# A change to a kernel

A Trainium2 kernel in raw Bass. Each change is traced through the code before it is run; then its result is given, and at the end why.

## The inputs

From the reference program:

~~~python
D_MODEL = 1024
BATCH = 1
SEQ = 512
DEPTH = 1
CHUNK = 64
CONV_CH = D_MODEL
CONV_WIDTH = 31
SG_WIDTH = D_MODEL
SG_HEADS = 8
SG_HEAD_DIM = SG_WIDTH // SG_HEADS
SG_BLOCK = 128
N_GROUPS = 4
EXPERTS_PER_GROUP = 8
N_EXPERTS = N_GROUPS * EXPERTS_PER_GROUP
TOP_K = 2
D_EXPERT = D_MODEL // 2
EXPERT_BLOCK = 256
IN_COLS = 2 * CONV_CH + 2 * SG_WIDTH + 2 * D_MODEL
EPS = 1e-6
N_HEADS_A = 8
HEAD_DIM_A = 64
N_IDX_HEADS = 16
IDX_DIM = 64
TOPK_MAX = 256
N_HEADS_B = 8
QK_NOPE_DIM = 64
QK_ROPE_DIM = 32
V_DIM_B = 64
Q_LORA = 384
KV_LORA = 256
D_MIX = N_HEADS_A * HEAD_DIM_A + N_HEADS_B * V_DIM_B
D_FF = 2816
ROPE_THETA = 10000.0
Q_BLOCK = 128
PROJ_SIZES = (
    N_HEADS_A * HEAD_DIM_A,
    HEAD_DIM_A,
    HEAD_DIM_A,
    N_IDX_HEADS * IDX_DIM,
    IDX_DIM,
    N_IDX_HEADS,
    Q_LORA,
    KV_LORA,
    QK_ROPE_DIM,
)
D_PROJ = sum(PROJ_SIZES)
_drawn_inputs = setup_inputs
def setup_inputs(seed=0):
    out = dict(first_inputs(seed))
    for name, value in second_inputs(seed + 1).items():
        if name != "x":
            out[name + "_2"] = value
    return out
def setup_inputs(seed=0):
    import zlib
    import numpy as np
    out = dict(_drawn_inputs(seed))
    spreads = {}
    factors = {'conv_ln_g': 2.897,
     'sg_ln_g': 3.708,
     'sg_ln_b': 3.307,
     'b_sg': 4.55,
     'b_router_group': 3.818,
     'b_router_expert': 4.312,
     'g_q_lat_2': 5.801,
     'g_kv_lat_2': 3.269,
     'g_ffn2_2': 3.158}
    for name, (base, spread) in spreads.items():
        noise = np.random.default_rng([zlib.crc32(name.encode()), seed]).standard_normal(out[name].shape)
        drawn = base * np.exp(spread * noise) if base else spread * noise
        out[name] = __import__('jax').numpy.asarray(drawn.astype(out[name].dtype))
    for name, factor in factors.items():
        out[name] = (out[name] * factor).astype(out[name].dtype)
    return out
~~~

## The kernel

This version passes the check below. Parts that the changes do not touch are left out, as marked.

~~~python
from contextlib import ExitStack
import numpy as np
import concourse.bass as bass
from concourse import mybir
P = 128
T = 512
TT = T // P
D = 1024
KT = D // P
EPS = 1e-6
CONV_W = 31
PAD = CONV_W - 1
HEADS_SG = 8
DVE_CONV = 6
N_OWN = D // P - DVE_CONV
SG_CHUNK = 64
GROUPS, PER_GROUP = 4, 8
EXPERTS = GROUPS * PER_GROUP
D_EXP = 512
TOP = 2
CAP, CAP_BITS = 64, 6
PASSES = (TOP * T) // CAP + EXPERTS
FF = 2816
FT = FF // P
HALF = D // 2
HALF_T = T // 2
BIG = 1.0e5
NEG = -1.0e30
FAR = -3.0e38
MARK = -3.3e38
AWAY = 99.0
HA, HDA, HI, HB = 8, 64, 16, 8
NOPE, ROPE, VB = 64, 32, 64
QL, KVL = 384, 256
C_QA, C_KA, C_VA, C_QI = 0, 512, 576, 640
C_KI, C_WI, C_CQ, C_CKV, C_KR = 1664, 1728, 1744, 2128, 2384
NARROW = 384
TOPK = 128
RAW, SPLIT = 4, 2
WSLOTS = 3
CK, CN = 2, 512
F32 = mybir.dt.float32
F32R = mybir.dt.float32r
I32 = mybir.dt.int32
ALU = mybir.AluOpType
ACT = mybir.ActivationFunctionType
AX = mybir.AxisListType
C_IN, G_IN, N_IN = 0, 0, 12
C_SGO, G_SGO = 48, 12
C_CVO, G_CVO = 56, 14
C_WO, G_WO = 64, 16
C_UP = [72, 186]
G_UP = [18, 38]
N_UP = 11
C_DN = [116, 230]
G_DN = [29, 49]
C_MIX, G_MIX, N_MIX = 158, 31, 5
C_MO, G_MO = 178, 36
PRODUCTS = ("A11B11", "S3T3", "A12B21", "S2T2", "A22T4", "S1T1", "S4B22")
QUARTERS = {0: (0, 0), 2: (1, 0), 6: (1, 1)}
TERM_OF = {1: 0, 3: 1, 4: 2, 5: 3}
# ... lines 62 to 67 stand in the diff
K_CB = 640
K_IOTA = 1152
K_TOK = 1216
K_HALF = 1220
K_CA = 1224
K_SA, K_CBT, K_SB = K_CA + T, K_CA + 2 * T, K_CA + 3 * T
K_N = K_CA + 4 * T
K_Q = K_N
K_I2 = K_Q + P + 2 * T
K_ALL = K_I2 + T
def constants():
    c = np.zeros((P, K_ALL), np.float32)
    p = np.arange(P)
    c[:, K_ID:K_ID + P] = np.eye(P)
    c[:, K_ONE:K_ONE + P] = 1
    c[:, K_UP:K_UP + P] = p[:, None] < p[None, :]
    def rotation(starts, half):
        m = np.zeros((P, P), np.float32)
        for s in starts:
            for j in range(half):
                m[s + half + j, s + j] = -1
                m[s + j, s + half + j] = 1
        return m
    c[:, K_RA:K_RA + P] = rotation((0, HDA), HDA // 2)
    c[:, K_RB:K_RB + P] = rotation((NOPE,), ROPE // 2)
    c[:, K_CB + 384:K_CB + 512] = np.where(p[None, :] <= p[:, None], 0, NEG)
    c[:, K_IOTA:K_IOTA + 64] = np.arange(64)
    c[:, K_TOK:K_TOK + TT] = p[:, None] + P * np.arange(TT)
    c[:, K_HALF] = p // CAP
    def angles(dim):
        inv = np.float32(10000.0) ** (-np.arange(0, dim, 2, dtype=np.float32) / np.float32(dim))
        return np.arange(T, dtype=np.float32)[None, :] * inv.astype(np.float32)[:, None]
    a = angles(HDA)[p % (HDA // 2)]
    c[:, K_CA:K_CA + T], c[:, K_SA:K_SA + T] = np.cos(a), np.sin(a)
    b = angles(ROPE)[p % (ROPE // 2)]
    rope = ((p >= NOPE) & (p < NOPE + ROPE))[:, None]
    c[:, K_CBT:K_CBT + T] = np.where(rope, np.cos(b), 1)
    c[:, K_SB:K_SB + T] = np.where(rope, np.sin(b), 0)
    c[:, K_Q:K_Q + P] = rotation(range(0, P, ROPE), ROPE // 2)
    c[:, K_Q + P:K_Q + P + T], c[:, K_Q + P + T:K_I2] = np.cos(b), np.sin(b)
    c[:, K_I2:K_ALL] = 2 * np.arange(T)
    return c
def program(nc, A, out):
    with ExitStack() as ctx:
        def sb(name, n, dt=F32):
            return ctx.enter_context(nc.sbuf_tensor(name, [P, n], dt))
        def sem(name):
            return ctx.enter_context(nc.semaphore(name))
        NR = GROUPS + EXPERTS
        const = sb("const", K_N)
        vec = sb("vec", 432)
        wr_ = sb("w_router", KT * NR + NR)
        scatter_row = sb("scatter_row", PASSES + 4, I32)
        sched = sb("schedule", 2 * PASSES + 3 + EXPERTS, I32)
        e_int = sb("expert_of_pass", 2 * PASSES, I32)
        mix_gain = sb("mix_gain", 8)
        g_cur = [sb(f"gather_now{b}", 1, I32) for b in range(2)]
        s_cur = [sb(f"scatter_now{b}", 1, I32) for b in range(2)]
        pos_i = sb("slot_of_token", TT * TOP, I32)
        row_gain = sb("gathered_row_gain", 8)
        gather_row = sb("gather_row", PASSES + 4, I32)
        eps_t = sb("eps", 3)
        sb("up_to_a_boundary", 5)
        xT_ = sb("xT", KT * T)
        raw_ = sb("w_raw", RAW * CK * CN)
        with nc.sbuf_tensor("expert_down_third", [P, 2 * SPLIT * CK * CN], F32) as wd3_:
            pass
        whi_ = sb("w_hi", SPLIT * CK * CN, F32R)
        wlo_ = sb("w_lo", SPLIT * CK * CN, F32R)
        stat_mean = sb("stat_mean", T)
        stat_std = sb("stat_std", T)
        eps_col = eps_t[:, 0:1]
        sq_ = sb("sq", 2 * T)
        junk = sb("unused_squares", T)
        def tiles(t, n=T):
            return t[:, :].rearrange("p (k n) -> p k n", n=n)
        xT, sq = tiles(xT_), tiles(sq_)
        raw = raw_[:, :].rearrange("p (s k n) -> p s k n", s=RAW, k=CK)
        whi = whi_[:, :].rearrange("p (s k n) -> p s k n", s=SPLIT, k=CK)
        wlo = wlo_[:, :].rearrange("p (s k n) -> p s k n", s=SPLIT, k=CK)
# ... lines 148 to 172 left out
        with ExitStack() as c1:
# ... lines 174 to 178 left out
            with ExitStack() as c2:
                act_ = c2.enter_context(nc.sbuf_tensor("products", [P, FT * T], F32))
                s2_ = c2.enter_context(nc.sbuf_tensor("token_sums_2", [P, N_UP * HALF_T], F32))
                s4_ = c2.enter_context(nc.sbuf_tensor("token_sums_4", [P, N_UP * HALF_T], F32))
                dx_ = c2.enter_context(nc.sbuf_tensor("down_operands", [P, DSLOTS * 4 * HALF_T], F32R))
                s1_ = c2.enter_context(nc.sbuf_tensor("token_sums_1", [P, N_UP * HALF_T], F32))
# ... lines 185 to 202 left out
        dxh, dxl = (dx_[:, :].rearrange("p (s f k n) -> p s f k n", s=DSLOTS, f=2, k=CK)[:, :, f] for f in range(2))
# ... lines 204 to 251 left out
        w_lo = sem("w_lo_ready")
        w_used = sem("w_used")
# ... lines 254 to 301 left out
        def square(eng, src, gain=1.0):
            if cnt["sq_act"] >= 2:
                eng.wait_ge(sq_u, cnt["sq_act"] - 1)
            eng.activation(sq[:, cnt["sq_act"] % 2, :], src, ACT.Square, scale=gain).then_inc(sq_r, 1)
            cnt["sq_act"] += 1
        def squares(eng, src, tile_wait, n=KT, gain=None):
            for k in range(n):
                tile_wait(k)
                square(eng, src[:, k, :], 1.0 if gain is None else gain[:, k:k + 1])
# ... lines 311 to 328 left out
        def rows_ready(eng, stage, half, t):
            if stage % 2 and half and t != 1:
                eng.wait_ge(x1_r, rows_before(stage, 1) + (1 if t else 2))
            elif stage % 2 or t == TT - 1:
# ... lines 333 to 335 left out
        def turn_half(eng, bt, half, ready=None, ts=range(TT)):
            for t in ts:
                if ready is not None:
# ... lines 339 to 352 left out
        def square_row(eng, out, src, total):
            eng.wait_ge(rsq_r, cnt["rsq"])
            eng.activation(out, src, ACT.Square, accum_out=total).then_inc(rsq_r, 1)
# ... lines 356 to 395 left out
        def load_chunk(eng, c, slot, src, second=None, n2=0):
            if not isinstance(c, int) or c >= RAW:
                eng.wait_ge(w_lo, c - RAW + 1)
            if second is None:
                eng.dma_start(raw[:, slot, :, :], src).then_inc(w_raw[slot], 16)
            else:
                eng.dma_start(raw[:, slot, :, 0:CN // 2], src).then_inc(w_raw[slot], 16)
                eng.dma_start(raw[:, slot, :, CN // 2:CN], second).then_inc(w_raw2[slot], 16)
        def split_hi(eng, c0, k, i=0, step=0, up=None, n=CN):
            slot = (c0 + k) % RAW
            eng.wait_ge(w_raw[slot], 16 * ((c0 + k) // RAW + 1) + i * (16 * step // RAW))
            if up is not None:
                eng.wait_ge(w_raw2[slot], 16 * (up // RAW + 1) + i * (16 * step // RAW))
            if step or c0 + k >= SPLIT:
                eng.wait_ge(w_used, c0 + k - SPLIT + 1 + i * step)
            eng.activation(whi[:, (c0 + k) % SPLIT, :, 0:n], raw[:, slot, :, 0:n], ACT.Copy).then_inc(w_hi, 1)
        def split_lo(eng, c0, k, i=0, step=0, n=CN):
            slot, s = (c0 + k) % RAW, (c0 + k) % SPLIT
            eng.wait_ge(w_hi, c0 + k + 1 + i * step)
            eng.tensor_tensor(wlo[:, s, :, 0:n], raw[:, slot, :, 0:n], whi[:, s, :, 0:n].bitcast(F32),
                              ALU.subtract).then_inc(w_lo, 1)
# ... lines 417 to 420 left out
        def mul_chunk(eng, c0, k, g, kts, xh, xl, first, last, i=0, step=0, ms=range(4)):
            s = (c0 + k) % SPLIT
            eng.wait_ge(w_lo, c0 + k + 1 + i * step)
# ... lines 424 to 428 left out
            mm.then_inc(w_used, 1)
        def mul_group(eng, c0, g, xh, xl, i=0, step=0):
            if step or g >= 2:
                eng.wait_ge(evac[g % 2], seen(g) - 1 + i * (step // 8))
            for k in range(4):
                mul_chunk(eng, c0, k, g, (2 * k, 2 * k + 1), xh, xl, k == 0, k == 3, i, step)
        def mul_groups(eng, c0, g0, n, xh, xl):
# ... lines 436 to 439 left out
            if pairs - lo > 1:
                with eng.Fori(lo, pairs) as i:
# ... lines 442 to 456 left out
        def stat(o, t=None):
            return small[:, o:o + TT] if t is None else small[:, o + t:o + t + 1]
        def row(name, n):
            src = A[name]
            src = src.rearrange("o h q -> o (h q)") if len(src.shape) == 3 else src
            return src.to_broadcast([P, n])
        def x1_ready(eng, half, t):
            rows_ready(eng, 0, half, t)
        def sp_vectors(sp):
            for name, (o, n) in at.items():
                src = A[name]
                src = src.rearrange("(k p) -> k p", p=P) if len(src.shape) == 1 else \
                    src.rearrange("o (k p) -> (o k) p", p=P)
                sp.dma_start(vec_rows[o % P:o % P + n, o // P, :], src).then_inc(vec_in, 16)
# ... lines 471 to 530 left out
        def mul_rows(eng, c, g, kts, xh, xl, first, last):
            s = c % SPLIT
            eng.wait_ge(w_lo, c + 1)
# ... lines 534 to 542 left out
            mm.then_inc(w_used, 1)
        def pe_block1(pe):
# ... lines 545 to 577 left out
            def turn_rows(src, t):
                b = (4, 6, 0, 2)[t]
                for k in range(KT):
                    mm = pe.transpose(psum[:, b + k // 4, (k % 4) * P:(k % 4 + 1) * P], src[:, k, t * P:(t + 1) * P], ident)
# ... lines 582 to 611 left out
            def first_chunk():
                s = C_IN % SPLIT
                pe.wait_ge(w_lo, C_IN + 1)
# ... lines 615 to 619 left out
                mm.then_inc(w_used, 1)
# ... lines 621 to 691 left out
        def act_block1(act):
            def read_group(g):
                act.wait_ge(w_used, C_IN + 4 * g + 4)
# ... lines 695 to 721 left out
            def square_rows(src, i, mean, sum_):
# ... lines 723 to 725 left out
                act.activation(row_squares, src[:, t, :], ACT.Square, bias=stat(mean, t), accum_out=stat(sum_, t)).then_inc(
# ... lines 727 to 823 left out
        def dve_block1(dve):
# ... lines 825 to 845 left out
            def read_glu(g):
                dve.wait_ge(w_used, C_IN + 4 * g + 4)
# ... lines 848 to 853 left out
            done = [0]
            def convolve(n):
                for i in range(done[0], min(done[0] + n, KT * (CONV_W - 1))):
# ... lines 857 to 866 left out
                done[0] += n
# ... lines 868 to 895 left out
            def read_gated(g, name, gate_):
                dve.wait_ge(w_used, 4 * g + 4)
# ... lines 898 to 972 left out
        def residual_rows(dve, stage, half, used, scale=None, ts=range(TT)):
            g = ROWS_G[stage] + half
            for t in ts:
                if t < TT - 1:
                    dve.wait_ge(row_done, (TT - 1) * (stage + half) + stage // 2 + t + 1)
                else:
                    dve.wait_ge(w_used, used)
                rows = rows_tok[:, t, half * HALF:half * HALF + HALF]
                if scale is None:
# ... lines 982 to 986 left out
        moe = {n: sem("moe_" + n) for n in (
            "h_tok", "h_dram", "routed", "table",
            "tables", "x_t", "x", "gu", "act", "prod", "h_t", "h", "y", "pass", "done", "begun", "sums", "drained", "pair", "prepared", "hot", "spread", "gu_half")}
# ... lines 990 to 1036 left out
        def expert_rows(name, e, k):
            src = A[name].rearrange("o e (h p k) n -> (o e) p h k n", p=P, k=k)
            return src[e] if isinstance(e, int) else src[bass.ds(e, 1)].rearrange("o p h k n -> p (o h) k n")
        def load_gate_up(sp, e, b, hs=(0, 1)):
            for h in hs:
                landed = (w_gu, w_gu2)[h]
                for w, name in enumerate(("w_expert_gate", "w_expert_up")):
                    src = A[name].rearrange("o e (h p k) n -> (o e) h p k n", p=P, k=KT // 2)
                    src = src[e, h] if isinstance(e, int) else src[bass.ds(e, 1), h].rearrange("o p k n -> p (o k) n")
                    sp.dma_start(wgu[b][:, w, h * KT // 2:(h + 1) * KT // 2, :], src).then_inc(landed[b], 16)
# ... lines 1047 to 1057 left out
        def sp_moe(sp):
            sp.wait_ge(w_used, C_WO)
# ... lines 1060 to 1064 left out
            sp.wait_ge(w_used, C_WO + 8)
# ... lines 1066 to 1074 left out
            def end_of(i, b):
                o = S_END + WSLOTS * i + b
                place = sched[0:1, o:o + 1] if isinstance(i, int) else sched[0:1, bass.ds(o, 1)]
# ... lines 1078 to 1088 left out
            with sp.Fori(1, EXPERTS // WSLOTS) as i:
# ... lines 1090 to 1095 left out
            sp.wait_ge(moe["done"], 1)
# ... lines 1097 to 1103 left out
        def logits_part(pe, k):
            if k < 4:
                pe.wait_ge(xt_a, k + 1)
            elif k % 2 == 0:
# ... lines 1108 to 1116 left out
        def pe_moe(pe):
# ... lines 1118 to 1141 left out
            def turn(n, b):
                pe.wait_ge(gathered[b], 16 * (n // 2 + 1) if isinstance(n, int) else n * 8 + (16 - 8 * b))
                if not isinstance(n, int) or n >= 2:
# ... lines 1145 to 1148 left out
            def gate_up(n, b, w, halfway, turns):
                for k in range(KT):
                    if k == KT // 2:
                        if halfway is not None:
# ... lines 1153 to 1161 left out
            def down(n, b, w):
# ... lines 1163 to 1168 left out
            def turns_of(n):
                return pe.value_load(sched[0:1, n:n + 1] if isinstance(n, int) else sched[0:1, bass.ds(S_TURN + n, 1)],
                                     min_val=0, max_val=EXPERTS // WSLOTS)
            def slot_of(n):
                return pe.value_load(sched[0:1, S_SLOT + n:S_SLOT + n + 1] if isinstance(n, int)
# ... lines 1174 to 1193 left out
            def second_half(n, b):
                turns, slot = turns_of(n), slot_of(n)
                def down_of(w):
                    pe.wait_ge(w_dn[w], turns * 16 + 16)
                    down(n, b, w)
                pe.wait_ge(moe["h"], n + 1)
                if not isinstance(n, int) or n >= 2:
# ... lines 1201 to 1214 left out
            pe.sem_inc(moe["pass"], 1)
# ... lines 1216 to 1225 left out
            with pe.Fori(1, PASSES // 2) as i:
# ... lines 1227 to 1250 left out
        def act_moe(act):
# ... lines 1252 to 1267 left out
            def pass2(n, b):
                act.wait_ge(moe["gu"], n + 2)
                if not isinstance(n, int) or n >= 2:
# ... lines 1271 to 1279 left out
            with act.Fori(1, PASSES // 2) as i:
# ... lines 1281 to 1293 left out
        def dve_moe(dve):
            dve.wait_ge(tables_in, 48)
            dve.tensor_tensor(both_gains, gain_of("norm_final_g"), gain_of("g_ffn1_2"), ALU.mult).then_inc(gain_r, 1)
            dve.wait_ge(w_lo, C_WO + 8)
# ... lines 1298 to 1416 left out
            def weighted(n, b):
                dve.wait_ge(moe["pass"], n + 2)
                if not isinstance(n, int) or n >= 2:
                    dve.wait_ge(scattered[b], (n - b) * 8)
                w = row_weight[:, n:n + 1] if isinstance(n, int) else row_weight[:, bass.ds(n, 1)]
# ... lines 1422 to 1433 left out
            with dve.Fori(1, PASSES // 2) as i:
# ... lines 1435 to 1437 left out
            n = last_pair(dve)
            h_in(n, 0)
            product(n + 1, 1)
            dve.sem_inc(moe["drained"], 1)
            for t in range(TT):
                sum_rows(dve, t)
        def sum_rows(dve, t):
            dve.wait_ge(y_in[t], 16)
            dve.tensor_tensor(rows_tok[:, t, :], y_tok[:, t, 0, :], rows_tok[:, t, :], ALU.add).then_inc(moe["pair"], 1)
            dve.wait_ge(moe["pair"], 2 * t + 1)
            dve.tensor_tensor(rows_tok[:, t, :], y_tok[:, t, 1, :], rows_tok[:, t, :], ALU.add).then_inc(moe["pair"], 1)
        def sum_last(dve, t):
            dve.wait_ge(moe["spread"], t + 1)
            dve.wait_ge(moe["pair"], 2 * t + 2)
            b = (4 + 2 * t) % 8
            if t < TT - 1:
                dve.tensor_tensor(rows_tok[:, t, :], psum[:, b:b + 2, :].rearrange("p b n -> p (b n)"), rows_tok[:, t, :],
                                  ALU.add).then_inc(moe["sums"], 1)
                return
            for q in range(2):
                cols = slice(q * T, q * T + T)
                dve.tensor_tensor(rows_tok[:, t, cols], psum[:, b + q, :], rows_tok[:, t, cols], ALU.add).then_inc(
                    moe["sums"], 1)
        def pool_moe(pool):
            pool.wait_ge(lg_u, KT)
            pool.memset(ar1[:, 24576:25600], 0.0).then_inc(idx_r, 1)
            pool.wait_ge(moe["tables"], 1)
            pool.wait_ge(moe["h_dram"], 16 * TT)
            def gather(n, b):
                if not isinstance(n, int) or n >= 2:
                    pool.wait_ge(moe["x_t"], n - 1)
                if isinstance(n, int) and n < 2:
                    now = gather_row[:, n:n + 1]
                    pool.sem_inc(idx_r, 1)
                else:
                    g = gather_row[:, n:n + 1] if isinstance(n, int) else gather_row[:, bass.ds(n, 1)]
                    now = g_cur[b][:, 0:1]
                    pool.tensor_copy(g_cur[b][:, :], g).then_inc(idx_r, 1)
                    pool.wait_ge(idx_r, 4 if isinstance(n, int) and n == 2 else 2 * n - 1)
                pool.sem_inc(moe["begun"], 1)
                pool.indirect_dma_start(xg[b], None, h_dram[:, :], bass.IndirectOffsetOnAxis(ap=now, axis=0),
                                        bounds_check=2 * T - 1, oob_is_err=False).then_inc(gathered[b], 16)
            def scatter(n, b):
                s = scatter_row[:, n:n + 1] if isinstance(n, int) else scatter_row[:, bass.ds(n, 1)]
                if not isinstance(n, int) or n >= 2:
                    pool.wait_ge(scattered[b], (n - b) * 8)
                pool.tensor_copy(s_cur[b][:, :], s).then_inc(idx_r, 1)
                pool.wait_ge(idx_r, 2 * n + 6)
                pool.wait_ge(moe["y"], n + 1)
                pool.sem_inc(moe["begun"], 1)
                pool.indirect_dma_start(y_dram[:, :], bass.IndirectOffsetOnAxis(ap=s_cur[b][:, 0:1], axis=0), y_row[b], None,
                                        bounds_check=2 * TOP * T - 1, oob_is_err=False).then_inc(scattered[b], 16)
            pool.wait_ge(moe["prepared"], 64)
            pool.wait_ge(idx_r, 1)
            gather(0, 0)
            gather(1, 1)
            gather(2, 0)
            pool.wait_ge(moe["tables"], 2)
            def two(i):
                for b in range(2):
                    gather(2 * i + 3 + b, 1 - b)
                    scatter(2 * i + b, b)
            two(0)
            total = pool.value_load(sched[0:1, S_END + EXPERTS - 1:S_END + EXPERTS], min_val=EXPERTS, max_val=PASSES)
            with pool.Fori(1, PASSES // 2) as i:
                with pool.If(i * 2 + 2 < total):
                    two(i)
            n = last_pair(pool)
            for b in range(2):
                pool.wait_ge(scattered[b], n * 8)
                pool.wait_ge(gathered[b], n * 8 + (32 - 16 * b))
            pool.sem_inc(moe["done"], 1)
            pool.wait_ge(moe["prepared"], 80)
            for b in range(2):
                pool.tensor_copy(token_col[:, b:b + 1], gather_row[:, bass.ds(n + b, 1)]).then_inc(idx_r, 1)
                pool.wait_ge(idx_r, 2 * n + 5 + 2 * b)
                pool.sem_inc(moe["begun"], 1)
                pool.tensor_scalar(hot_of[b], junk[:, :], const[:, K_HALF:K_HALF + 1], token_col[:, b:b + 1], ALU.add,
                                   ALU.is_equal).then_inc(idx_r, 1)
            pool.wait_ge(idx_r, 2 * n + 8)
            pool.sem_inc(moe["hot"], 2)
        fgate_r = sem("ffn_gate_ready")
        sums_r = sem("token_sums_ready")
        terms_r = [sem(f"weight_terms_ready{j}") for j in range(2)]
        terms = [[nc.dram_tensor(f"weight_terms{j}{n}", (P, N_UP, CN), F32, kind="Internal").ap() for n in range(4)]
                 for j in range(2)]
        dx_hi = sem("down_operand_hi_ready")
        dx_lo = sem("down_operand_lo_ready")
        first_kept = sem("down_first_product_kept")
        joined = sem("down_sums_joined")
        fscaled_r = sem("ffn_gate_scaled")
        fprod_r = sem("ffn_products_scaled")
        diag = ar3[:, 24576:25088]
        kept = sq_[:, :].rearrange("p (t n) -> p t n", t=2)
        row_junk = ar3[:, 8192:9216]
        over_root = stat_std[:, :].unsqueeze(1).to_broadcast([P, 2, T])
        def pair_size(m):
            return min(CK, N_UP - CK * m)
        def down_weights(j):
            return A[f"w{j + 1}_down_2"].rearrange("o (k e p) n -> p e (o k) n", e=2, p=P)
        def weight_quarter(down, m, e, half):
            return down[:, e, CK * m:CK * m + pair_size(m), half * CN:half * CN + CN]
        def term(j, n, m):
            return terms[j][n][:, CK * m:CK * m + pair_size(m), :]
        def weights_of(down, j, prod, m):
            if prod in QUARTERS:
                return weight_quarter(down, m, *QUARTERS[prod])
            return term(j, TERM_OF[prod], m)
        def raw_of_down(j, x):
            return raw[:, (C_DN[j] + x) % RAW, 0:pair_size(x % N_CH), :]
        def operand_of(x):
            prod, m = x // N_CH, x % N_CH
            ks, first, second = slice(CK * m, CK * m + pair_size(m)), slice(0, HALF_T), slice(HALF_T, T)
            return (act[:, ks, 0, first], act[:, ks, 0, second], act[:, ks, 1, first], s2[:, ks, :],
                    act[:, ks, 1, second], s1[:, ks, :], s4[:, ks, :])[prod]
        def down_slots(x):
            s, n = x % DSLOTS, pair_size(x % N_CH)
            third = hlo_[:, 4 * T:8 * T].rearrange("p (f k n) -> p f k n", f=2, k=CK)
            high, low = (whi[:, s], wlo[:, s]) if s < SPLIT else (third[:, 0], third[:, 1])
            return high[:, 0:n, :], low[:, 0:n, :], dxh[:, s, 0:n, :], dxl[:, s, 0:n, :]
        def sp_ffn(sp, j):
            gate = A[f"w{j + 1}_gate_2"].rearrange("o (k p) n -> p (o k) n", p=P)
            up = A[f"w{j + 1}_up_2"].rearrange("o (k p) n -> p (o k) n", p=P)
            down = A[f"w{j + 1}_down_2"].rearrange("o (k p) n -> p (o k) n", p=P)
            H = CN // 2
            def load_group(g, i=0, ks=range(4)):
                c = (g + 2 * i) * H
                cols = slice(c, c + H) if isinstance(c, int) else bass.ds(c, H)
                for k in ks:
                    load_chunk(sp, C_UP[j] + 4 * g + k + 8 * i, (C_UP[j] + k) % RAW, gate[:, 2 * k:2 * k + 2, cols],
                               up[:, 2 * k:2 * k + 2, cols])
            if j == 0:
                sp.wait_ge(moe["drained"], 1)
                load_group(0, ks=(0,))
                sp.wait_ge(moe["spread"], 1)
                load_group(0, ks=(1,))
                sp.wait_ge(moe["spread"], TT)
                load_group(0, ks=(2, 3))
                load_group(1)
            with sp.Fori(1 - j, N_UP // 2) as i:
                for g in range(2):
                    load_group(g, i)
            load_group(N_UP - 1)
            down = down_weights(j)
            sp.wait_ge(terms_r[j], TERMS)
            for x in range(N_DN):
                prod, m = x // N_CH, x % N_CH
                sp.wait_ge(w_lo, C_DN[j] + x - RAW + 1)
                sp.dma_start(raw[:, (C_DN[j] + x) % RAW, 0:pair_size(m), :], weights_of(down, j, prod, m)).then_inc(
                    w_raw[(C_DN[j] + x) % RAW], 16)
            if j:
                sp.wait_ge(joined, 16)
# ... lines 1590 to 1614 stand in the diff
                k = g + 2 * i
                k = slice(k, k + 1) if isinstance(k, int) else bass.ds(k, 1)
                n = N_SUM_OPS * j + 4 * g + 8 * i
                a11, a12 = act[:, k, 0, 0:HALF_T], act[:, k, 1, 0:HALF_T]
                a21, a22 = act[:, k, 0, HALF_T:T], act[:, k, 1, HALF_T:T]
                pool.tensor_tensor(a21, a11, a21, ALU.subtract).then_inc(sums_r, 1)
                pool.wait_ge(sums_r, n + 1)
                pool.tensor_tensor(s2[:, k, :], a22, a21, ALU.add).then_inc(sums_r, 1)
                pool.wait_ge(sums_r, n + 2)
# ... lines 1624 to 1635 stand in the diff
                turn_half(pe, 4, 0, lambda t: pe.wait_ge(moe["sums"], max(t + 1, 2)))
                hold_clock(pe, 0, 2)
                def second_halves(t):
                    pe.wait_ge(lo_r, 4 * KT + 4)
                    pe.wait_ge(moe["sums"], TT + 1)
                first_group(pe, C_UP[j], G_UP[j], 4, second_halves, 3)
            else:
                first_group(pe, C_UP[j], G_UP[j], 6, lambda t: group_read(pe, G_MO + 1), 2)
            mul_groups(pe, C_UP[j] + 4, G_UP[j] + 1, N_UP - 1, hhi, hlo)
            banks = (4, 6, 0, 2, 4, 0, 2)
            group_read(pe, G_DN[j] - 2)
            for x in range(N_DN):
                prod, m = x // N_CH, x % N_CH
                if m == 0:
                    if prod == 2:
                        group_read(pe, G_DN[j] - 1)
                    if prod == 4:
                        pe.wait_ge(first_kept, j + 1)
                        pe.wait_ge(joined, 8 * j + 1)
                    if prod == 5:
                        pe.wait_ge(joined, 8 * j + 4)
                    if prod == 6:
                        pe.wait_ge(joined, 8 * j + 5)
                pe.wait_ge(w_lo, C_DN[j] + x + 1)
                pe.wait_ge(dx_lo, N_DN * j + x + 1)
                w_h, w_l, x_h, x_l = down_slots(x)
                n = pair_size(m)
                order = [(a, t) for t in range(2) for a in range(n)] if m == N_CH - 1 else \
                    [(a, t) for a in range(n) for t in range(2)]
                for a, t in order:
                    f, o = slice(t * P, t * P + P), psum[:, banks[prod] + t, :]
                    begin, end = m == 0 and a == 0, m == N_CH - 1 and a == n - 1
                    pe.matmul(o, x_h[:, a, f], w_h[:, a, :], start=begin, stop=False)
                    pe.matmul(o, x_l[:, a, f], w_h[:, a, :], start=False, stop=False)
                    mm = pe.matmul(o, x_h[:, a, f], w_l[:, a, :], start=False, stop=end)
                    if x == N_DN - 1 and t == 0:
                        mm.then_inc(row_done, 1)
                mm.then_inc(w_used, 1)
                if j == 0 and x == 6 * N_CH + 2:
                    group_read(pe, G_DN[0])
                    turn_half(pe, 4, 0)
        def act_ffn(act, j):
            def gate(g, i=0):
                act.wait_ge(fscaled_r, N_UP * j + g + 1 + 2 * i)
                act.activation(gated[:, g % 2, :, :], gated[:, g % 2, :, :], ACT.Silu).then_inc(fgate_r, 1)
            def group(g, i=0, step=0, ks=range(4)):
                for k in ks:
                    if k == 3 and g:
                        gate(g - 1, i)
                    split_hi(act, C_UP[j] + 4 * g, k, i, step, up=16 + 4 * N_UP * j + 4 * g + k)
            group(0, ks=(0,))
            if j == 0:
                for t in range(TT):
                    if t == TT - 1:
                        act.wait_ge(gain_r, 2)
                        turned_high(act, 4, 4, both_gains, range(4))
                    act.wait_ge(moe["sums"], t + 1 if t < TT - 1 else TT + 1)
                    square_row(act, row_junk, rows_tok[:, t, :], stat(X_SQ, t))
                group(0, ks=(1,))
                act.wait_ge(rsq_r, cnt["rsq"])
                act.activation(stat(X_INV), stat(X_SQ), ACT.Sqrt, bias=eps_col, scale=1.0 / D).then_inc(rroot_r, 1)
                group(0, ks=(2,))
                turned_high(act, 4, 4, both_gains, range(4, KT))
                for t in range(TT):
                    if t == 2:
                        group(0, ks=(3,))
                    act.wait_ge(x3_r, t + 1)
                    square_row(act, row_junk, rows_tok[:, t, :], stat(V_SQ, t))
                act.wait_ge(rsq_r, cnt["rsq"])
                act.activation(stat(V_INV), stat(V_SQ), ACT.Sqrt, bias=eps_col, scale=1.0 / D).then_inc(rroot_r, 1)
            else:
                square_half(act, 2, 1, range(TT - 1))
                group(0, ks=(1,))
                square_half(act, 2, 1, (TT - 1,))
                root_of_halves(act, 5)
                group(0, ks=(2,))
                turned_high(act, 6, 4, gain_of("g_ffn2_2"), range(4, KT))
                group(0, ks=(3,))
            group(1, ks=(0, 1))
            group(1, ks=(2, 3))
            group(2)
            with act.Fori(1, (N_UP - 1) // 2) as i:
                for g in (1, 2):
                    group(g, i, 8)
            for x in range(N_DN):
                prod, m = x // N_CH, x % N_CH
                w_h, _, x_h, _ = down_slots(x)
                r = C_DN[j] + x
                act.wait_ge(w_raw[r % RAW], 16 * (r // RAW + 1))
                act.wait_ge(w_used, C_DN[j] + (x - 1 if x < SPLIT else x - 2 if x >= DSLOTS else 0))
                act.activation(w_h, raw_of_down(j, x), ACT.Copy).then_inc(w_hi, 1)
                if prod == 0:
                    group_read(act, G_UP[j] + min(CK * m + CK, N_UP) - 1)
                else:
                    act.wait_ge(sums_r, N_SUM_OPS * j + 4 * min(CK * m + CK, N_UP))
                act.activation(x_h, operand_of(x), ACT.Copy).then_inc(dx_hi, 1)
                if x == 2:
                    gate(N_UP - 1)
                if x == N_CH + 2:
                    act.wait_ge(w_used, C_DN[j] + N_CH)
# ... lines 1736 to 1738 left out
                if j == 0 and x == 6 * N_CH + 4:
                    act.wait_ge(w_lo, C_DN[0] + 6 * N_CH)
                    turned_high(act, 5, 4, gain_of("g_mix_2"), range(4))
        def dve_ffn(dve, j):
            def scaled(g, i=0):
                dve.wait_ge(w_used, C_UP[j] + 4 * g + 4 + 8 * i)
                b = 4 * ((G_UP[j] + g) % 2)
                dve.tensor_tensor(gated[:, g % 2, :, :], psum[:, b:b + 2, :], over_root, ALU.mult).then_inc(fscaled_r, 1)
            def products(g, i=0):
                dve.wait_ge(fgate_r, N_UP * j + g + 1 + 2 * i)
                b = 4 * ((G_UP[j] + g) % 2) + 2
                dve.tensor_tensor(gated[:, g % 2, :, :], gated[:, g % 2, :, :], over_root, ALU.mult).then_inc(fprod_r, 1)
                dve.wait_ge(fprod_r, N_UP * j + g + 1 + 2 * i)
                kt = 2 * g + 4 * i
                kt = slice(kt, kt + 2) if isinstance(kt, int) else bass.ds(kt, 2)
                dve.tensor_tensor(act_tiles[:, kt, :], gated[:, g % 2, :, :], psum[:, b:b + 2, :],
                                  ALU.mult).then_inc(evac[g % 2], 1)
            def group(g, i=0, step=0):
                for k in range(4):
                    if k == 1 and g == 1 and isinstance(i, int):
                        spread_read(dve, 1 + 2 * j, 4)
                    split_lo(dve, C_UP[j] + 4 * g, k, i, step)
# ... lines 1761 to 1793 left out
            with dve.Fori(1, (N_UP - 1) // 2) as i:
# ... lines 1795 to 1798 left out
            def add_bank(used, b, rows, scale=0.5):
                dve.wait_ge(w_used, C_DN[j] + used)
# ... lines 1801 to 1805 left out
            def after(x):
                if x == 2:
                    products(N_UP - 1)
# ... lines 1809 to 1819 left out
                if x == 4 * N_CH + 2:
                    dve.wait_ge(w_used, C_DN[j] + 4 * N_CH)
# ... lines 1822 to 1842 left out
            def last_rows():
                for t in range(2):
                    if t == 0:
                        dve.wait_ge(row_done, 2 * (TT - 1) * (j + 1) + j + 1)
                    else:
                        dve.wait_ge(w_used, C_DN[j] + N_DN)
# ... lines 1849 to 1851 left out
            for x in range(N_DN):
                w_h, w_l, x_h, x_l = down_slots(x)
                if x == 2:
                    scaled(N_UP - 1)
                dve.wait_ge(w_hi, C_DN[j] + x + 1)
                dve.tensor_tensor(w_l, raw_of_down(j, x), w_h.bitcast(F32), ALU.subtract).then_inc(w_lo, 1)
# ... lines 1858 to 1935 left out
        def sp_mix(sp):
            wv = A["w_in_2"].rearrange("o (k p) n -> p (o k) n", p=P)
            def cols(k, dst, src, n, s):
                slot = (C_MIX + k) % RAW
                sp.dma_start(raw[:, slot, :, dst:dst + n], wv[:, 2 * (k % 4):2 * (k % 4) + 2, src:src + n]).then_inc(s, 16)
            with nc.allow_non_contiguous_dma(reason="narrow columns"):
                for k in range(4):
                    sp.wait_ge(w_lo, C_MIX + k - RAW + 1)
                    cols(k, 0, C_KA, 64, w_raw[(C_MIX + k) % RAW])
                    for dst, src, n in ((64, C_KI, 64), (128, C_VA, 64), (192, C_KR, ROPE), (224, C_WI, 2 * HI),
                                        (256, C_CKV, P)):
                        cols(k, dst, src, n, kv_cols[k % 4])
# ... lines 1948 to 1950 left out
            for k in range(12, 16):
                sp.wait_ge(w_lo, C_MIX + k - RAW + 1)
                cols(k, 0, C_CKV + P, P, w_raw[(C_MIX + k) % RAW])
                cols(k, P, C_CQ, QL, kv_cols[k % 4])
            sp.wait_ge(w_used, C_MIX)
# ... lines 1956 to 1969 left out
            for g in range(2):
                for k in range(4):
                    load_chunk(sp, C_MO + 4 * g + k, (C_MO + k) % RAW,
                               wo[:, 2 * MO_K[k]:2 * MO_K[k] + 2, CN * g:CN * g + CN])
                    if g == 1 and k == 1:
                        sp.wait_ge(w_used, C_MIX + 20)
# ... lines 1976 to 2029 left out
        def pe_mix(pe):
            first_group(pe, C_MIX, G_MIX, 5, lambda t: group_read(pe, G_DN[0] + 1), 2, range(3))
            def rotate_rows(rs):
                group_read(pe, G_MIX + rot_group[rs[0]])
                for r in rs:
                    src, kind = ropes[r]
                    pe.matmul(psum[:, rot_bank[r], :], rot_of[kind], src, start=True, stop=True).then_inc(mx["rot"], 1)
# ... lines 2037 to 2121 left out
            for u in range(len(units) + 6):
# ... lines 2123 to 2126 left out
                elif u < len(units) and u % 2 == 0:
# ... lines 2128 to 2240 left out
        def dve_mix(dve):
            dsts = [ar3[:, 2560:4096], ar3[:, 18688:20736], ar3[:, 20736:22784], ar3[:, 4096:6144], ar3[:, 0:2048]]
            def read_group(g):
                dve.wait_ge(w_used, C_MIX + 4 * g + 4)
# ... lines 2245 to 2263 left out
            def rotated(r):
                src = ropes[r][0]
                dve.wait_ge(mx["rot_read"], r + 1)
                dve.wait_ge(mx["cos"], r + 1)
                if r:
                    dve.tensor_tensor(src, cos_at(r), pr[:, r % 3, :], ALU.add).then_inc(mx["rope"], 1)
# ... lines 2270 to 2315 left out
            done = 0
            def choose_to(n):
                nonlocal done
                while done < n:
                    choose(done)
                    done += 1
# ... lines 2322 to 2417 left out
        def pool_mix(pool):
            pool.wait_ge(tables_in, 48)
            pool.wait_ge(w_used, C_MIX)
# ... lines 2421 to 2502 left out
        def _(pool):
            pool_block1(pool)
            pool_terms(pool, 0)
# ... lines 2506 to 2552 left out
~~~

## The check

Each version is built for the chip and then run in the instruction-level simulator with its race detector on. The run must end, and the outputs must be finite and agree with the reference within bounds. A version can fail by a data race, a semaphore race, a deadlock, NaN or inf, wrong values, a read of memory that it has not written, or a refusal by the build. The simulator fills memory that was never written with NaN and refuses most reads of bytes that still belong to an earlier tile.

## Change 1, to the kernel above

~~~diff
--- before.py
+++ after.py
@@ -62,6 +62,8 @@
 N_CH = (N_UP + 1) // 2
 N_DN = len(PRODUCTS) * N_CH
 DSLOTS, TERMS = 3, 16 * 8 * N_CH
+TERM_STEPS = ((0, (0, 1)), (1, (0, 0)), (2, (1, 0)), (3, (0, 1)), (0, (1, 1)), (3, (0, 0)), (1, 0), (2, 1))
+TERMS_AHEAD, TERMS_FROM = 2, 16
 ROWS_G = (G_WO, G_DN[0], G_MO, G_DN[1])
 TURNED = (19, 32, 39)
 K_ID, K_ONE, K_UP, K_RA, K_RB = 0, 128, 256, 384, 512
@@ -1590,25 +1592,21 @@
                 sp.dma_start(sq_[:, :], A["g_final_2"].rearrange("(o d) -> o d", o=1).to_broadcast([P, D])).then_inc(
                     tables_in, 16)
         N_SUM_OPS = 4 * N_UP
+        def term_step(pool, j, n):
+            step, m = n // N_CH, n % N_CH
+            down = down_weights(j)
+            to, source = TERM_STEPS[step]
+            src = weight_quarter(down, m, *source) if isinstance(source, tuple) else term(j, source, m)
+            if n in (4 * N_CH, 6 * N_CH, 7 * N_CH):
+                pool.wait_ge(terms_r[j], 16 * n)
+            elif n >= TERMS_AHEAD:
+                pool.wait_ge(terms_r[j], 16 * (n - TERMS_AHEAD + 1))
+            pool.dma_start(term(j, to, m), src, accum_op=ALU.add if step >= 4 else ALU.bypass).then_inc(terms_r[j], 16)
         def pool_terms(pool, j):
-            down = down_weights(j)
-            def term_dma(n, src, step=None):
-                for m in range(N_CH):
-                    pool.dma_start(term(j, n, m), src(m), accum_op=ALU.bypass if step is None else ALU.add).then_inc(
-                        terms_r[j], 16)
-            def quarter(e, half):
-                return lambda m: weight_quarter(down, m, e, half)
-            term_dma(0, quarter(0, 1))
-            term_dma(1, quarter(0, 0))
-            term_dma(2, quarter(1, 0))
-            term_dma(3, quarter(0, 1))
-            pool.wait_ge(terms_r[j], 4 * N_CH * 16)
-            term_dma(0, quarter(1, 1), 1)
-            term_dma(3, quarter(0, 0), 1)
-            pool.wait_ge(terms_r[j], 6 * N_CH * 16)
-            term_dma(1, lambda m: term(j, 0, m), 1)
-            pool.wait_ge(terms_r[j], 7 * N_CH * 16)
-            term_dma(2, lambda m: term(j, 1, m), 1)
+            if j == 0:
+                pool.wait_ge(w_used, TERMS_FROM)
+            for n in range(8 * N_CH):
+                term_step(pool, j, n)
         def pool_ffn(pool, j):
             def token_sums(g, i=0):
                 pool.wait_ge(evac[g % 2], seen(G_UP[j] + g) + i)
@@ -1624,12 +1622,17 @@
                 pool.tensor_tensor(s4[:, k, :], s2[:, k, :], a12, ALU.subtract).then_inc(sums_r, 1)
                 pool.tensor_tensor(s1[:, k, :], s2[:, k, :], a11, ALU.subtract).then_inc(sums_r, 1)
             if j == 0:
-                pool_terms(pool, 1)
-            token_sums(0)
-            token_sums(1)
-            with pool.Fori(1, (N_UP - 1) // 2) as i:
-                for g in range(2):
-                    token_sums(g, i)
+                for g in range(N_UP - 1):
+                    for n in range(5 * g, min(5 * g + 5, 8 * N_CH)):
+                        term_step(pool, 1, n)
+                    token_sums(g)
+            else:
+                token_sums(0)
+                token_sums(1)
+                with pool.Fori(1, (N_UP - 1) // 2) as i:
+                    for g in range(2):
+                        token_sums(g, i)
+            pool.wait_ge(w_lo, C_DN[j] + N_CH)
             token_sums(N_UP - 1)
         def pe_ffn(pe, j):
             if j == 0:
~~~

### Trace

1. The hunks in order.
   - Hunk 1 adds `TERM_STEPS` (eight pairs), `TERMS_AHEAD = 2` and `TERMS_FROM = 16`.
   - Hunk 2 replaces `term_dma` by `term_step(pool, j, n)`, one DMA per call into the DRAM tensors `terms[j]`. It adds waits on `terms_r[j]` between the DMAs, and a `w_used` wait before the j = 0 terms.
   - Hunk 3 interleaves the j = 1 terms with `token_sums(0..9)` in `pool_ffn(pool, 0)`, keeps the `Fori` for j = 1, and adds `pool.wait_ge(w_lo, C_DN[j] + N_CH)` before the last `token_sums`.

2. Constants: `N_UP = 11` gives `N_CH = 6`, `N_DN = 42`, `TERMS = 16*8*6 = 768`. There are 48 term DMAs per j, each adding 16, so the total of 768 still matches `sp.wait_ge(terms_r[j], TERMS)`.

3. Is `TERM_STEPS` the same algebra? Steps 0 to 3 copy quarters (0,1), (0,0), (1,0), (0,1) into terms 0, 1, 2, 3. Step 4 adds (1,1) to term 0 and step 5 adds (0,0) to term 3. Step 6 is `(1, 0)`, where the source is an int, so term 1 gets term 0. Step 7 adds term 1 to term 2. The removed calls did the same in that order, and `accum_op` is ADD from step 4. Accumulating DMAs stay on the Pool queue, the only issuer that may accumulate. Values agree.

4. Are the data dependences among terms kept? The removed waits stood at 24, 36 and 42 DMAs. The new special case `n in (4 * N_CH, 6 * N_CH, 7 * N_CH)` is n = 24, 36, 42, with wait values 384, 576, 672. At each of these exactly n DMAs have been issued, so the value is the full count. Step 5 (n = 30..35) needs step 3, already complete at n = 24. Step 6 needs steps 1 and 4, complete at 36; step 7 needs steps 2 and 6, complete at 42. No read or accumulate of a term is unordered, so the DRAM contents are safe.

5. The other waits are `pool.wait_ge(terms_r[j], 16 * (n - TERMS_AHEAD + 1))`, that is 16·(n−1). Trips by hand:
   - n = 0 and n = 1: no wait, and two DMAs are issued, both incrementing `terms_r[0]`.
   - n = 2: wait for 16. DMA 0 and DMA 1 are both outstanding, able to bring 32.
   - n = 3: wait for 32, with DMAs 0, 1 and 2 issued, 48 possible.
   - n = 25: wait for 384, already met by the n = 24 wait.
   - n = 26: wait for 400, with DMAs 24 and 25 outstanding, 416 possible.
   - n = 47: wait for 736, with 47 issued, 752 possible.

6. Can the value 16 at n = 2 be reached only by DMA 0? Both DMAs go out on the Pool queue with nothing between them. The Trainium skill's DMA page says that a DMA's 16 increments come from engines that finish independently. It adds that two DMAs in flight on one semaphore can let a wait for an earlier one pass on the later one's increments, and it asks for one semaphore per in-flight slot. So 16 can be ten from DMA 0 and six from DMA 1, or all of DMA 1. Issue order on the Pool queue does not repair this, since that page makes no promise of completion in issue order. The wait can therefore be met by different increments.

7. Does it matter that no data hangs on this wait? The wait only throttles, so the values stay right by step 4. But the check counts a semaphore race by itself, apart from a data race. Nothing on the printed path from DMA 0 to the wait at n = 2 uses a second semaphore or an earlier full-count wait to make the set of increments unique.

8. Comparison with the older DMA semaphores in view: `w_raw[slot]` has one semaphore per raw slot, refilled only after `w_lo`. `gathered[b]` and `scattered[b]` go by buffer, and `landed = (w_gu, w_gu2)[h]` separates two halves issued on the same queue. The old term waits were all full counts. The partial count is a new pattern among the printed lines.

9. `pool.wait_ge(w_used, TERMS_FROM)`: PE raises `w_used` once per chunk, 48 chunks in the first product, so 16 comes early. Pool has already finished `pool_block1` in its stream, as `pool_block1(pool)` precedes `pool_terms(pool, 0)`. The omitted parts of block 1 are not judged, but no printed PE wait before chunk 16 needs anything Pool does after it.

10. Interleave for j = 1 terms: g = 0 issues n = 0..4, g = 4 issues 20..24, g = 9 issues 45..47 by the `min`. All 48 are covered. `token_sums(g)` with g = 2..9 and i = 0 uses `evac[g % 2]`, `k = g` and `n = 4*g`; the loop form gave g' + 2i, 4g' + 8i and `seen(...) + i`. For g = 7 that was g' = 1, i = 3: k = 7, n = 28, the same. The values agree.

11. Can `pool.wait_ge(w_lo, C_DN[j] + N_CH)` hang? For j = 0 it needs 122, the sixth down chunk split by DVE. That split waits for ACT's `w_hi`; ACT at x = 5 waits `w_used >= C_DN + 3`, so PE must have finished x = 0..2. Those are product 0, whose operand is `act[:, ks, 0, first]`; its ACT condition is `group_read`, not `sums_r`. ACT first needs all 44 sums at x = 11, because x = 6 asks 8 and x = 10 asks 40. SP's loads wait on `terms_r[0]`, whose DMAs were issued long before. For j = 1 all 48 terms were issued in `pool_ffn(pool, 0)`. Some DVE lines between are left out; the printed chain has no cycle.

12. Does the late last `token_sums` race with a reader? It writes `a21` and `s2`, `s4`, `s1` for k = 10. The readers at products 1, 3, 4, 5, 6 wait `sums_r` for m = 5 with count 44, which includes those four increments. Product 0 and product 2 read `a11` and `a12`, which Pool does not write. That place closes.

13. Weighing: term values, loop coverage, the `w_lo` wait and the sums hold. The fault that remains is the sliding throttle on one shared DMA semaphore, present from n = 2 of the j = 0 terms, early in the run and on every schedule with two DMAs outstanding. What could save it is a detector that treats DMAs of one queue as finishing in order; the documented behaviour does not support that. The forecast is a semaphore race on `terms_r[0]`, reported before any output is compared.

Verdict before the run: it fails with a semaphore race (chance of passing: 27 in 100).

### Result

The version failed with a semaphore race.

~~~text
SemaphoreRace: Pool (I-1040) waits for semaphore $200 weight_terms_ready0 >= 16, which can be met by Pool (I-1037) (incremented it to 16) and also by Pool (I-1038) (incremented it to 32): on hardware the wait may pass after either.
~~~

## Trying a fix

Step 6 found this: Pool I-1040 is the wait at n = 2 for 16 on `weight_terms_ready0`, and I-1037 and I-1038 are DMAs 0 and 1. Each semaphore needs one DMA in flight; alternating the two existing semaphores supplies that and keeps two DMAs outstanding.

~~~diff
--- before.py
+++ after.py
@@ -1582,5 +1582,6 @@
             load_group(N_UP - 1)
             down = down_weights(j)
-            sp.wait_ge(terms_r[j], TERMS)
+            for landed in terms_r:
+                sp.wait_ge(landed, (j + 1) * TERMS // TERMS_AHEAD)
             for x in range(N_DN):
                 prod, m = x // N_CH, x % N_CH
@@ -1598,9 +1599,12 @@
             to, source = TERM_STEPS[step]
             src = weight_quarter(down, m, *source) if isinstance(source, tuple) else term(j, source, m)
+            issued = 8 * N_CH * j + n
+            lane = issued % TERMS_AHEAD
             if n in (4 * N_CH, 6 * N_CH, 7 * N_CH):
-                pool.wait_ge(terms_r[j], 16 * n)
-            elif n >= TERMS_AHEAD:
-                pool.wait_ge(terms_r[j], 16 * (n - TERMS_AHEAD + 1))
-            pool.dma_start(term(j, to, m), src, accum_op=ALU.add if step >= 4 else ALU.bypass).then_inc(terms_r[j], 16)
+                for landed in terms_r:
+                    pool.wait_ge(landed, 16 * (issued // TERMS_AHEAD))
+            elif issued >= TERMS_AHEAD:
+                pool.wait_ge(terms_r[lane], 16 * (issued // TERMS_AHEAD))
+            pool.dma_start(term(j, to, m), src, accum_op=ALU.add if step >= 4 else ALU.bypass).then_inc(terms_r[lane], 16)
         def pool_terms(pool, j):
             if j == 0:
~~~

Every DMA now waits for all earlier increments of its own semaphore, so each Pool wait is a full count. SP waits for 384 on both for j = 0 and 768 for j = 1; the j = 1 increments come after the counted ones. Counts at n = 24, 36, 42 divide evenly. The risks are a left-out use of `terms_r` and a fault in the interleaving or the `w_lo` wait that the first message hid. A pass is likelier than not. Chance of passing: 80 in 100.

The patched version passed the check.

The run confirms that the Pool and SP waits on both semaphores, as patched, pass the check; the patched version was not run on a chip. The patch cures the fault and keeps two DMAs outstanding. It also adds direct waits: DMA 0 of j = 1 now waits for DMA 46 of j = 0, and DMA 1 for DMA 47. The printed code shows no second place to mend. The try's sentence that each semaphore needs one DMA in flight is too strict as a rule: the old waits let many DMAs share a semaphore and took all of them, and only a wait for part of them needs the separation. No run tested a hunk alone.

## Why change 1 failed

The message sets the rule, and the Trainium skill's DMA page agrees: while several unordered DMAs are in flight on one semaphore, a wait that leaves out some of their increments does not name the DMA that it waits for. Before the change every wait on `terms_r[j]` was a full count. In the failing version the data still rest on full counts: 384, 576, 672, and SP's 768. By the code the early pass only loosens a throttle and changes no value; the failing version was not run on a chip.

The trace in hindsight. Steps 5 and 6 decided it and hold: two outstanding DMAs, a wait for 16, 32 possible. The result also settles the doubt in step 13 over a detector that might assume completion in queue order: this one does not.

Step 12 has one slip: it counts product 4 among the readers of what Pool writes, but its operand `act[:, ks, 1, second]` is `a22`, which Pool only reads.

Step 10's `evac` equivalence rests on `seen`, whose definition is left out. Step 11 leans on left-out DVE lines, as it says, and step 9 on left-out parts of block 1. The patched version keeps the `w_used` and `w_lo` waits and the interleave unchanged and passes, which supports those closings for the simulator only.

To carry over. When a change adds a sliding wait on a semaphore shared by several DMAs, compare the wait value with the total of all increments that may have arrived by then. If it is smaller, each increment that it does not count must be ordered after the wait, or after the increments that it counts (as DMA 24 is at n = 25, since it was issued after the wait for 384). Otherwise different DMAs can meet it, even if no data depend on that wait.
